# A change to a kernel

A Trainium2 kernel in raw Bass for eight cores. Each change is traced through the code before it is run; then its result is given, and at the end why.

## The inputs

From the reference program:

~~~python
D_MODEL = 1024
BATCH = 8
SEQ = 2048
DEPTH = 1
HEAD_DIM = 64
ATTN_GROUPS = ((128, 1), (512, 4), (2048, 16))
HEADS_PER_GROUP = 8
N_HEADS = HEADS_PER_GROUP * len(ATTN_GROUPS)
ATTN_WIDTH = N_HEADS * HEAD_DIM
ATTN_OUT = HEADS_PER_GROUP * HEAD_DIM
POOL_WINDOWS = (2, 4, 8, 16)
POOL_WIDTH = D_MODEL // 2
POOL_GROUP = POOL_WIDTH // len(POOL_WINDOWS)
D_FF = ((8 * D_MODEL // 3 + 255) // 256) * 256
ROPE_THETA = 10000.0
RMS_EPS = 1e-6
Q_BLOCK = 64
NEG_INF = -1e30
IN_SPLITS = (POOL_WIDTH, ATTN_WIDTH, ATTN_WIDTH, ATTN_WIDTH, D_MODEL, D_MODEL)
IN_WIDTH = sum(IN_SPLITS)
kernel_name = "hybrid_pool_dilated_attn_gated_encoder"
def setup_inputs(seed: int = 0) -> dict:
    key = jax.random.key(seed)
    ks = jax.random.split(key, 16)
    f32 = jnp.float32
    def w(k, shape, fan_in):
        return jax.random.normal(k, shape, f32) * (fan_in ** -0.5)
    def gain(k):
        return 1.0 + 0.05 * jax.random.normal(k, (DEPTH, D_MODEL), f32)
    return {
        "x": jax.random.normal(ks[0], (BATCH, SEQ, D_MODEL), f32),
        "norm_mix_pre": gain(ks[1]),
        "w_in": w(ks[2], (DEPTH, D_MODEL, IN_WIDTH), D_MODEL),
        "w_pool_grp": w(ks[3], (DEPTH, len(POOL_WINDOWS), POOL_GROUP, POOL_GROUP), POOL_GROUP),
        "pool_scale": 1.0 + 0.1 * jax.random.normal(ks[4], (DEPTH, POOL_WIDTH), f32),
        "w_pool_br": w(ks[5], (DEPTH, POOL_WIDTH, D_MODEL), POOL_WIDTH),
        "w_attn_br": w(ks[6], (DEPTH, ATTN_OUT, D_MODEL), ATTN_OUT),
        "w_out": w(ks[7], (DEPTH, D_MODEL, D_MODEL), D_MODEL),
        "norm_mix_post": gain(ks[8]),
        "norm_ffn_pre": gain(ks[9]),
        "w_ffn_gate": w(ks[10], (DEPTH, D_MODEL, D_FF), D_MODEL),
        "w_ffn_up": w(ks[11], (DEPTH, D_MODEL, D_FF), D_MODEL),
        "w_ffn_down": w(ks[12], (DEPTH, D_FF, D_MODEL), D_FF),
        "norm_ffn_post": gain(ks[13]),
    }
~~~

## The kernel

This version passes the check below. Parts that the changes do not touch are left out, as marked.

~~~python
import numpy as np
from contextlib import ExitStack
import concourse.bass as bass
import concourse.mybir as mybir
from concourse.bass_utils import run_bass_kernel_spmd
F32 = mybir.dt.float32
BF16 = mybir.dt.bfloat16
ALU = mybir.AluOpType
AF = mybir.ActivationFunctionType
S = 2048
D = 1024
NT = 16
# ... lines 13 to 17 left out
ARENA_WORDS = 52900
_CACHE = {}
class Tracker:
# ... lines 21 to 26 left out
        self.seen = {e: {} for e in self.q}
# ... lines 28 to 35 left out
    def _deps(self, reads, writes):
        deps = []
        for r in reads:
            t = self.lastw.get(r)
            if t:
                deps.append(t)
        for w in writes:
            t = self.lastw.get(w)
            if t:
                deps.append(t)
            deps.extend(self.readers.get(w, {}).items())
        return deps
    def _waits(self, eng, deps):
        need = {}
        for (s, v) in deps:
            if eng == "pe" and s == "pe":
                continue
            if s == "pe" and v > self.cnt["pe"]:
                raise AssertionError("wait on a future PE mark")
            if self.seen[eng].get(s, 0) < v:
                need[s] = max(need.get(s, 0), v)
        for s, v in need.items():
            self.seen[eng][s] = v
            sem = self.sem[s]
            self.log.append((eng, "wait", s, v))
            self.q[eng].append(lambda e, sem=sem, v=v: e.wait_ge(sem, v))
# ... lines 62 to 68 left out
    def op(self, eng, fn, reads=(), writes=(), mark=True):
        psr = tuple(r for r in reads if isinstance(r, tuple) and r[0] == "ps")
        if psr:
            writes = tuple(writes) + psr
        self._waits(eng, self._deps(reads, writes))
        if mark:
            self.cnt[eng] += 1
            sem = self.sem[eng]
            self.q[eng].append(lambda e, fn=fn, sem=sem: fn(e).then_inc(sem, 1))
            tok = (eng, self.cnt[eng])
        else:
            self.q[eng].append(lambda e, fn=fn: fn(e))
            tok = (eng, self.cnt[eng] + 1)
        self.log.append((eng, "op", tok, mark))
        self._record(tok, reads, writes)
    def dma(self, qeng, key, fn, reads=(), writes=()):
        if key not in self.sem:
            self._mk(key)
        self._waits(qeng, self._deps(reads, writes))
# ... lines 88 to 95 left out
    def inherit(self, new, old):
        got = {}
        for o in old:
            t = self.lastw.get(o)
            for s, v in ([t] if t else []) + list(self.readers.get(o, {}).items()):
                got[s] = max(got.get(s, 0), v)
        for n in new:
            d = self.readers.setdefault(n, {})
            for s, v in got.items():
                d[s] = max(d.get(s, 0), v)
    def barrier(self):
        deps = [(s, c) for s, c in self.cnt.items() if c > 0]
        for eng in self.q:
            self._waits(eng, deps)
def build_program(dbg=None, stop_after=99):
    nc = bass.Bass("TRN2", target_bir_lowering=False)
    def din(name, shape):
        return nc.dram_tensor(name, list(shape), F32, kind="ExternalInput").ap()
    x = din("x", (S, D))
    w_u = din("w_u", (128, 4096))
    w_qk = din("w_qk", (24, 128, 1024))
    w_v = din("w_v", (6, 128, 2048))
    w_gt = din("w_gt", (16, 128, 1024))
    w_pgrp = din("w_pgrp", (512, 128))
    pscale = din("pscale", (128, 4))
    w_pbr = din("w_pbr", (512, D))
    w_abr = din("w_abr", (512, D))
    w_out = din("w_out", (D, D))
    gains = din("gains", (4, D))
# ... lines 125 to 131 stand in the diff
    dbg_out = {}
    if dbg:
        for name, shape in dbg.items():
            dbg_out[name] = nc.dram_tensor("dbg_" + name, list(shape), F32, kind="ExternalOutput").ap()
    with ExitStack() as es:
        arena = es.enter_context(nc.sbuf_tensor("arena", [128, ARENA_WORDS], F32))
        ps = es.enter_context(nc.psum_tensor("ps", [128, 4096], F32))
        tk = Tracker(nc, es)
        _CACHE['tk'] = tk
        def f32v(off, n):
            return arena[:, off:off + n]
        def bfv(off, nwords):
            return arena[:, off:off + nwords].bitcast(BF16)
        def bank(k, n=1):
            return ps[:, k * 512:(k + n) * 512]
        def MM(out, lhsT, rhs, start=True, stop=True, reads=(), writes=(), mark=False, shared=False):
            if shared:
                tk.op("pe", lambda e: e.matmul(out, lhsT=lhsT, rhs=rhs, start=start, stop=stop, skip_group_check=True),
                      reads, writes, mark)
            else:
                tk.op("pe", lambda e: e.matmul(out, lhsT=lhsT, rhs=rhs, start=start, stop=stop), reads, writes, mark)
        def TR(out, in_, reads=(), writes=(), mark=False):
            tk.op("pe", lambda e: e.transpose(out, in_, ident), reads, writes, mark)
        def ACT(out, in_, func, reads=(), writes=(), scale=None, accum_out=None):
            kw = {}
            if scale is not None:
                kw["scale"] = scale
            if accum_out is not None:
                kw["accum_out"] = accum_out
            tk.op("act", lambda e: e.activation(out=out, in_=in_, func=func, **kw), reads, writes)
        def TT(out, in0, in1, op, reads=(), writes=(), eng="dve"):
            tk.op(eng, lambda e: e.tensor_tensor(out=out, in0=in0, in1=in1, op=op), reads, writes)
        def STT(out, in0, scalar, in1, op0, op1, reads=(), writes=()):
# ... lines 165 to 172 left out
        def VCOPY(out, in_, reads=(), writes=()):
            tk.op("dve", lambda e: e.tensor_copy(out=out, in_=in_), reads, writes)
        def RCP(out, in_, reads=(), writes=()):
            tk.op("dve", lambda e: e.reciprocal(out=out, in_=in_), reads, writes)
        def MEMSET(out, val, reads=(), writes=()):
            tk.op("dve", lambda e: e.memset(out, val), reads, writes)
        def DMA(qeng, key, out, in_, reads=(), writes=()):
            tk.dma(qeng, key, lambda e: e.dma_start(out=out, in_=in_), reads, writes)
        dump_n = [0]
        def DUMP(name, src, res):
            if name in dbg_out:
                tk.barrier()
                dst = dbg_out[name]
                DMA("pool", "c0", dst, src, reads=res, writes=("dbg" + name,))
                tk.barrier()
        O_HT = 0
        O_C1 = 8192
        O_SM = 13312
        A = 13824
        hT = bfv(O_HT, 8192).rearrange("p (c t) -> p c t", c=8)
# ... lines 193 to 197 left out
        O_V = A + 4096
        O_QK = A + 16384
        O_WR = A + 28672
        O_WV = A + 32768
        O_CS = A + 34816
        oattnT = bfv(A, 4096).rearrange("p (j t) -> p j t", j=4)
        mixedT = bfv(O_CS, 4096).rearrange("p (g t) -> p g t", g=4)
        stat_i = [0]
        epsb = stat[:, 120:121]
        MEMSET(epsb, EPS, writes=("epsb",))
        st1 = stat[:, 56:104].rearrange("p (k i) -> p k i", k=3)
        MEMSET(st1[:, 0, :], 0.0, writes=tuple(("st1", i) for i in range(NT)))
# ... lines 210 to 223 left out
        band = bfv(O_C1 + 4608, 320).rearrange("p (g x) -> p g x", g=4)
        icnt = f32v(O_SM + 128, 64).rearrange("p (g v t) -> p g v t", g=4, v=2)
        wgrp = [bfv(o_, 64) for o_ in (O_C1 + 4928, O_C1 + 4992, O_C1 + 5056, O_SM + 192)]
        DMA("sp", "c0", f32v(O_SM, 128), c_pk[:, 0:128], writes=("smbf",))
# ... lines 228 to 236 stand in the diff
                DMA("sp", "c1", psc, pscale, writes=("psc",))
                DMA("sp", "c1", f32v(O_SM + 128, 64), c_icnt.partition_broadcast(128), writes=("C1i",))
                tk.retoken("c1", ("C1b", "psc", "C1i"))
        wring = [bfv(O_WR + i * 512, 512).rearrange("p (c f) -> p c f", c=8) for i in range(8)]
        Wv = [bfv(O_WV + i * 1024, 1024).rearrange("p (c f) -> p c f", c=8) for i in range(2)]
        units = [(jp, g) for jp in range(4) for g in range(3)]
        def issue_qk(u):
            jp, g = units[u]
            fc = g * 4 + jp
            for m in range(2):
                s_ = (u % 4) * 2 + m
                DMA("pool", "w%d" % s_, wring[s_].rearrange("p c f -> p (c f)"), w_qk[m * 12 + fc], writes=(("wr", s_),))
        def issue_v(w):
            DMA("pool", "v%d" % (w % 2), Wv[w % 2].rearrange("p c f -> p (c f)"), w_v[w], writes=(("Wv", w % 2),))
        xring = [f32v(O_V + 6144 + i * 1024, 1024) for i in range(6)]
# ... lines 252 to 259 stand in the diff
            sl = i % 6
            r = ("st1", i)
            ACT(hbf[i % 3], xring[sl], AF.Square, reads=(("xr", sl), r), writes=(("hbf", i % 3), r), accum_out=st1[:, 0, i:i + 1])
            tk.op("act", lambda e: e.activation(out=st1[:, 1, i:i + 1], in_=st1[:, 0, i:i + 1], func=AF.Ln, bias=epsb, scale=1.0 / D),
                  (r, "epsb"), (r,))
            ACT(st1[:, 2, i:i + 1], st1[:, 1, i:i + 1], AF.Exp, reads=(r,), writes=(r,), scale=-0.5)
        def p1_s2(i):
            sl = i % 6
            STT(hbf[i % 3], xring[sl], st1[:, 2, i:i + 1], g0, ALU.mult, ALU.mult, reads=(("xr", sl), ("st1", i), "g0"),
                writes=(("hbf", i % 3),))
        def p1_s3(i):
# ... lines 271 to 273 left out
            for c in range(8):
                TR(pb[:, c, :], hb[:, c * 128:(c + 1) * 128], reads=(("hbf", i % 3), "smbf"), writes=(("ps", k),),
                   mark=(c == 7))
        def p1_s4(i):
            k = i % 2
            pb = bank(k).bitcast(BF16).rearrange("p (c t) -> p c t", c=8)
            VCOPY(hT[:, :, i * 128:(i + 1) * 128], pb, reads=(("ps", k),), writes=(("hT", i),))
# ... lines 281 to 283 left out
        def p1_iter(t):
            for stg in reversed(range(4)):
                if 0 <= t - stg < NT:
                    P1[stg](t - stg)
            if t + 5 < NT:
                p1_s1(t + 5)
        HT_ALL = tuple(("hT", i) for i in range(NT))
        DUMP("hT", hT[:, 0, :], HT_ALL)
        def _rest():
# ... lines 293 to 296 left out
            cosT = [f32v(O_CS + q_ * 1024, 512) for q_ in range(4)]
            sinT = [f32v(O_CS + q_ * 1024 + 512, 512) for q_ in range(4)]
            Wu = bfv(O_WV, 2048).rearrange("p (c f) -> p c f", c=8)
            Wpb = bfv(O_WV, 2048).rearrange("p (g d) -> p g d", g=4)
            u2 = [bfv(O_V + 6144 + i * 1024, 1024).rearrange("p (i f) -> p i f", i=NT) for i in range(2)]
            gT = [bfv(o_, 1024) for o_ in (O_V + 8192, O_QK + 2048)]
            QT = [bfv(O_QK + s_ * 3072, 1024) for s_ in range(4)]
            KT = [[bfv(O_QK + s_ * 3072 + 1024 + h_ * 1024, 1024) for h_ in range(2)] for s_ in range(4)]
            Vf = [bfv(O_V + s_ * 3072, 3072) for s_ in range(4)]
# ... lines 306 to 311 stand in the diff
                    tk.op("pool", lambda e, o_=KT[s_][h_][z, :]: e.memset(o_, 0.0), (), (("Kz", s_), "pms"))
            xr_old = tuple(("xr", i) for i in range(6))
            pbanks = [[2, 3, 4, 5, 6, 7]]
            pb_i = [0]
# ... lines 316 to 318 left out
            def issue_gates(dc):
                for i_ in range(2):
                    s_ = (2 * dc + i_) % 8
                    DMA("pool", "w%d" % s_, gring[s_].rearrange("p c f -> p (c f)"),
                        w_gt[i_ * 8 + dc], writes=(("wr", s_),))
            clock = [0.0]
            held = []
            def later(lag, fn, tag=None):
                held.append((clock[0] + lag, fn, tag))
                held.sort(key=lambda h_: h_[0])
# ... lines 329 to 331 left out
            def flush_R(lag=0.0):
                flush_held(clock[0])
                while pendR and pendR[0][5] + lag <= clock[0]:
                    k, q_, outs, res, _, _ = pendR.pop(0)
                    MM(bank(k), rotR, qs[q_], start=False, stop=True, reads=(("qs", q_), "smbf"), writes=(("ps", k),),
# ... lines 337 to 345 stand in the diff
                while any(p_[0] == k for p_ in pendR):
                    clock[0] = max(clock[0], pendR[0][5])
                    flush_R()
                return k
            def qk_step(u, m, tb, after=None):
                jp, g = units[u]
                slot = u % 4
                buf = QT[slot] if m == 0 else KT[slot]
                k = pbank()
                s_ = slot * 2 + m
                for c in range(8):
                    MM(bank(k), wring[s_][:, c, :], hT[:, c, tb * 512:(tb + 1) * 512], start=(c == 0), stop=(c == 7),
                       reads=(("wr", s_),) + HT_ALL[4 * tb:4 * tb + 4], writes=(("ps", k),), mark=(c == 7))
                    if c < 7:
                        yield 1.0
                q_ = qs_i[0] % 3
                qs_i[0] += 1
                tsl = slice(tb * 512, (tb + 1) * 512)
                TT(qs[q_], bank(k), sinT[tb], ALU.mult, reads=(("ps", k), ("cs", tb)), writes=(("qs", q_),))
                TT(bank(k), bank(k), cosT[tb], ALU.mult, reads=(("cs", tb),), writes=(("ps", k),))
                outs = []
                for h_ in range(2) if m == 1 else (None,):
                    pr = slice(0, 128) if h_ is None else slice(64 * h_, 64 * h_ + 64)
                    b_ = buf if h_ is None else buf[h_]
                    if m == 1 and g == 0:
                        outs.append((b_[pr, tsl], bank(k)[pr, :]))
                    elif m == 1 and g == 1:
                        outs.append((b_[pr, :].rearrange("p (c l) -> p c l", c=4)[:, :, tb * 128:(tb + 1) * 128],
                                     bank(k)[pr, :].rearrange("p (l c) -> p c l", c=4)))
                    else:
                        outs.append((b_[pr, :].rearrange("p (c b a) -> p c b a", c=4, b=4)[:, :, :, tb * 32:(tb + 1) * 32],
                                     bank(k)[pr, :].rearrange("p (a b c) -> p c b a", b=4, c=4)))
                made[("u", u)] = made.get(("u", u), 0) + 1
                pendR.append((k, q_, outs, ("QK", slot, m, tb), None, clock[0]))
                if m == 1 and tb == 3:
                    if u + 4 < 12:
                        issue_qk(u + 4)
                    else:
                        issue_gates(u - 8)
                yield 1.0
            def v_step(w, n2):
                half, g = divmod(w, 3)
                s_ = w % 4
                k = pbank()
                for n in (2 * n2, 2 * n2 + 1):
                    for c in range(8):
# ... lines 392 to 401 left out
                        MM(bank(k)[:, (n % 2) * 256:(n % 2 + 1) * 256], lh, Wv[w % 2][:, c, :], start=(c == 0),
                           stop=(c == 7), reads=(("Wv", w % 2),) + hr, writes=(("ps", k),),
                           mark=(c == 7 and n % 2 == 1), shared=True)
                        if c < 7 or n % 2 == 0:
                            yield 0.5
                ACT(Vf[s_].rearrange("p (q a x) -> p q a x", a=3, x=64)[:, n2 * 4:n2 * 4 + 4, 0:3:2, :],
                    bank(k).rearrange("p (q a x) -> p q a x", a=2, x=64), AF.Copy, reads=(("ps", k), ("Vone", s_)),
                    writes=(("V", s_, n2),))
# ... lines 410 to 412 left out
                if w == 5 and n2 == 7:
                    tk.inherit(("Wu",), (("Wv", 0), ("Wv", 1)))
                    DMA("pool", "w6", Wu.rearrange("p c f -> p (c f)"), w_u, writes=("Wu",))
                yield 0.5
# ... lines 417 to 427 left out
            def run(units_, source):
                goal = clock[0] + units_
                while clock[0] < goal:
# ... lines 431 to 435 left out
                    d_ = next(cur[0], None)
                    if d_ is None:
                        cur[0] = None
                        continue
# ... lines 440 to 461 stand in the diff
                yield 0.25
# ... lines 463 to 469 stand in the diff
                    i = 4 * tb + j
                    parts = [(0, 0, 128, 0)]
                    if i == 0:
                        parts = [(0, 0, 8, 128), (0, 8, 128, 8)]
                    if i == NT - 1:
                        parts = [(0, 120, 128, 136), (0, 0, 120, 0)]
                    if i > 0:
                        parts.append((-1, 0, 8, 144))
                    if i < NT - 1:
# ... lines 479 to 485 stand in the diff
                a0, a1 = (8 if tb == 0 else 0), (504 if tb == 3 else 512)
                tk.op("act", lambda e, o_=gT[g % 2][:, tb * 512 + a0:tb * 512 + a1], i_=bank(k)[:, a0:a1], m_=inv:
                      e.mul(out=o_, in_=i_, mul=m_), (("ps", k),), (("grp", g % 2, tb),))
                for v, c0 in ((0, 0),) if tb == 0 else (((1, 504),) if tb == 3 else ()):
                    TT(gT[g % 2][:, tb * 512 + c0:tb * 512 + c0 + 8], bank(k)[:, c0:c0 + 8], icnt[:, g, v, :], ALU.mult,
                       reads=(("ps", k), "C1i"), writes=(("grpE", g % 2, tb),))
                yield 0.1
            def grp_step(g, tb):
                if g == 0 and tb == 0:
                    assert all(j_[1] >= 1000 for j_ in todo)
                    flush_R(-1000.0)
                    tk.inherit(tuple(("mixT", g_, q_) for g_ in range(4) for q_ in range(4)), tuple(("cs", q_) for q_ in range(4)))
                k = pbank()
                MM(bank(k), wgrp[g], gT[g % 2][:, tb * 512:(tb + 1) * 512],
                   reads=(("grp", g % 2, tb), ("grpE", g % 2, tb), "wgrp"), writes=(("ps", k),), mark=True)
                TS(mixedT[:, g, tb * 512:(tb + 1) * 512], bank(k), psc[:, g:g + 1], None, ALU.mult,
                   reads=(("ps", k), "psc"), writes=(("mixT", g, tb),))
                yield 1.0
            issue_v(0)
            vones(0)
# ... lines 506 to 511 stand in the diff
                           [(4 * (n_ % 4) + 8, 1, n_, f_) for n_, f_ in enumerate(u_steps(0))])
            def pro(t):
                return ready.pop(0)[3] if ready and ready[0][0] <= t else None
            for t in range(NT + 4):
# ... lines 516 to 532 stand in the diff
            tk.inherit(tuple(("Vone", s_) for s_ in (2, 3)), xr_old)
            vones(2)
            vones(3)
            tk.inherit(tuple(("oat", j, hh) for j in range(4) for hh in range(2)),
                       tuple(("hbf", i) for i in range(3)) + ("g0",))
# ... lines 538 to 542 left out
            for jp in range(4):
                for hh in range(2):
                    for g in range(3):
                        gt = 4 if g == 2 else 2
                        for b in range(NT // gt):
# ... lines 548 to 550 left out
            pt_i = [0]
            live = {}
            def emit_S(i):
                jp, hh, g, tl = groups[i]
                slot = (jp * 3 + g) % 4
# ... lines 556 to 562 stand in the diff
                Qv = QT[slot].rearrange("p (c b a) -> p c b a", c=4, b=4)
                for m, n in enumerate(tl):
                    o_ = bank(k)[:, m * W:(m + 1) * W]
                    if g == 0:
                        a0 = qwin(0, n)
                        r_ = Qv[:, :, :, a0:a0 + 16]
                        o_ = o_.rearrange("p (c b a) -> p c b a", c=4, b=4)
                    elif g == 1:
                        a0 = qwin(1, n)
                        r_ = Qv[:, n // 4, :, a0:a0 + 64]
                        o_ = o_.rearrange("p (b a) -> p b a", b=4)
                    else:
                        r_ = Qv[:, n // 4, n % 4, :]
                    MM(o_, KT[slot][hh][:, n * 128:(n + 1) * 128], r_, reads=qk + (("Kz", slot),), writes=(("ps", k),), mark=(m == len(tl) - 1))
# ... lines 577 to 583 left out
                else:
                    nt = NT if g == 0 else 4
# ... lines 586 to 589 left out
            def emit_norm(jp, hh, c):
# ... lines 591 to 594 left out
                while any(h_[2] == d_ for h_ in held):
# ... lines 596 to 600 left out
            def emit_PV(i):
                jp, hh, g, tl = groups[i]
                w = (jp // 2) * 3 + g
                s_ = w % 4
# ... lines 605 to 610 left out
                W = 512 // len(tl)
                for m, n in enumerate(tl):
# ... lines 613 to 621 left out
                    elif g == 1:
                        a0 = qwin(1, n)
                        c = n // 4
                        MM(bank(c).rearrange("p (b a) -> p b a", b=4)[:, :, a0:a0 + 64], lh,
                           PT[p_][:, m * W:(m + 1) * W].rearrange("p (b a) -> p b a", b=4),
                           start=False, stop=False, reads=rd, writes=(("ps", c),), mark=lastm, shared=True)
                    else:
                        c = n // 4
                        MM(bank(c)[:, (n % 4) * 128:(n % 4 + 1) * 128], lh, PT[p_][:, m * W:(m + 1) * W],
                           start=False, stop=lastm, reads=rd, writes=(("ps", c),), mark=lastm, shared=True)
# ... lines 632 to 634 left out
            def add(steps, rel, due):
                for n_, s_ in enumerate(steps):
                    jobs.append([rel, due, len(jobs), s_, 8.0])
# ... lines 638 to 654 left out
            NSG = 8
            sg = [f32v(O_QK + 3072 + i * 512, 512) for i in range(NSG)]
            raw = set()
            gseq = [(dc, tb, i_) for dc in range(8) for tb in range(4) for i_ in range(2)]
            g_done = [0]
            def gslot(n):
                return n if n < NSG else (n - NSG) % 8
            def g_step(n, act):
# ... lines 663 to 671 stand in the diff
                       reads=(("wr", s_),) + HT_ALL[4 * tb:4 * tb + 4], writes=(("ps", k),), mark=(c == 7))
                    if c < 7:
                        yield 1.0
                if not act:
                    raw.add(n)
                ACT(sg[gslot(n)], bank(k), AF.Sigmoid if act else AF.Copy, reads=(("ps", k),), writes=(("sg", gslot(n)),))
                g_done[0] = n + 1
                yield 1.0
            def addp(rel, due, fn, units_):
                jobs.append([rel, due, len(jobs), fn, units_])
            def pj(fn, *a):
                return lambda: fn(*a)
            for q in range(4):
                addp(100, 1000, pj(u_step, 0, q), 8.0)
            for tb in range(4):
                addp(104, 1000, pj(band_step, 0, tb), 2.0)
                addp(104, 1000, pj(u_step, 1, tb), 8.0)
# ... lines 689 to 701 stand in the diff
                return 1.5 if i >= 14 and i % 20 in (17, 18, 19, 0) else 0.875
            def pace(i):
                if i < 14:
                    return 18.4
# ... lines 706 to 708 left out
                for r in [r_ for r_ in rels if r_ > i] + [NG]:
                    best = min(best, sum(j_[4] for j_ in todo if j_[0] < r) / sum(wt(q_) for q_ in range(i, r)))
                return max(best * wt(i), 2.0)
            Wab = bfv(O_QK, 2048).rearrange("p (j d) -> p j d", j=4)
# ... lines 713 to 718 left out
            for i in range(NG + 1):
# ... lines 720 to 726 left out
                    clock[0] = goal + 10.0
                    flush_R()
                if i + 1 < NG and (len(sbanks) == 1 or i + 1 not in live):
                    emit_S(i + 1)
# ... lines 731 to 737 stand in the diff
            yield
            msumT = bfv(O_V, 8192).rearrange("p (c t) -> p c t", c=8)
# ... lines 740 to 749 stand in the diff
            for j in range(3):
                DMA("sp", "c1", f32v(O_C1 + j * 1024, 1024), gains[j + 1:j + 2, :].partition_broadcast(128), writes=(("C1g", j),))
            tk.retoken("c1", tuple(("C1g", j) for j in range(3)))
            pbanks[0] = [4, 5, 6, 7]
            ab_i = [0]
            fring = [bfv(o_, 512).rearrange("p (c f) -> p c f", c=8)
                     for o_ in [A + 25600 + i * 512 for i in range(6)] + [A + 18432, A + 18944]]
            def issue_ffn(f):
                for i_, wsrc in enumerate((w_fg, w_fu)):
                    s_ = (2 * f + i_) % 8
                    DMA("pool", "f%d" % s_, fring[s_].rearrange("p c f -> p (c f)"), wsrc[f], writes=(("fr", s_),))
# ... lines 761 to 764 left out
            while g_done[0] < 7:
                for _ in g_step(g_done[0], False):
                    pass
            for idx in range(32):
                dc, tb = divmod(idx, 4)
                if tb == 0:
                    if dc == 0:
                        tk.inherit(("Wout",), v_old)
                        DMA("pool", "w10", Wout, w_out.rearrange("(c p) d -> p c d", p=128), writes=("Wout",))
# ... lines 774 to 782 stand in the diff
                while g_done[0] < min(2 * idx + 2 + LOOK, 64):
                    for _ in g_step(g_done[0], True):
                        pass
                kA, kB = [2 * (ab_i[0] % 2), 2 * (ab_i[0] % 2) + 1]
                ab_i[0] += 1
                for g in range(4):
                    MM(bank(kA), Wpb[:, g, dc * 128:(dc + 1) * 128], mixedT[:, g, tsl], start=(g == 0), stop=(g == 3),
                       reads=("Wpb", ("mixT", g, tb)), writes=(("ps", kA),), mark=(g == 3))
                for j in range(4):
                    oj = oattnT[:, j, :].rearrange("p (c b a) -> p c b a", c=4, b=4)[:, :, :, tb * 32:(tb + 1) * 32]
                    MM(bank(kB), Wab[:, j, dc * 128:(dc + 1) * 128], oj, start=(j == 0),
                       stop=(j == 3), reads=("Wab", ("oat", j, 0), ("oat", j, 1)), writes=(("ps", kB),),
                       mark=(j == 3))
                for o_, kk in ((0, kA), (1, kB)):
                    n = 2 * idx + o_
                    s_ = gslot(n)
                    t_ = n % 4
                    if n in raw:
                        ACT(sg[s_], sg[s_], AF.Sigmoid, reads=(("sg", s_),), writes=(("sg", s_),))
                    if o_ == 0:
                        TT(tt_[t_], bank(kk), sg[s_], ALU.mult, reads=(("ps", kk), ("sg", s_)), writes=(("tt", t_),))
                    else:
                        abc = lambda v_: v_.rearrange("p (a b c) -> p a b c", b=4, c=4)
                        TT(abc(tt_[t_]), bank(kk).rearrange("p (c b a) -> p a b c", c=4, b=4), abc(sg[s_]), ALU.mult,
                           reads=(("ps", kk), ("sg", s_)), writes=(("tt", t_),))
                TT(msumT[:, dc, tsl], tt_[(2 * idx) % 4], tt_[(2 * idx + 1) % 4], ALU.add,
                   reads=(("tt", (2 * idx) % 4), ("tt", (2 * idx + 1) % 4)), writes=(("ms", dc, tb),))
            DUMP("msumT", msumT[:, 0, :], tuple(("ms", 0, tb) for tb in range(4)))
            yield
# ... lines 812 to 819 left out
            h2T = hT
            op_old = tuple(("wr", i) for i in range(8)) + ("Wpb",) + tuple(("mixT", g, tb) for g in range(4) for tb in range(4))
            tk.inherit(tuple(("xr", i) for i in range(3)) + tuple(("tA", i) for i in range(2)) +
# ... lines 823 to 825 left out
            hid = [bfv(o_, 1024) for o_ in hid_off]
            sring = [f32v(O_C1 + 3072 + i * 512, 512) for i in range(4)]
            Wd = bfv(A + 4096, 11264).rearrange("p (f d) -> p f d", f=NF)
            tk.inherit(tuple(("hid", f, tb) for f in range(4) for tb in range(4)),
                       tuple(("oat", j, hh) for j in range(4) for hh in range(2)))
            tk.inherit(tuple(("hid", f, tb) for f in range(4, 12) for tb in range(4)),
                       ("Wab",) + tuple(("sg", i) for i in range(NSG)) + tuple(("tt", i) for i in range(4)))
            tk.inherit(tuple(("sr", i) for i in range(4)), ("C1m", "C1b", "wgrp") + tuple(("PT", i) for i in range(6)))
# ... lines 834 to 840 stand in the diff
                           start=(c == 0), stop=(c == 7), reads=(("ms", c, i // 4), "Wout"),
                           writes=(("ps", kb + half),), mark=(c == 7))
                ta = i % 2
                pres = (("ps", kb), ("ps", kb + 1))
                rs, rr = rstd_act(bank(kb, 2), pres, tileA[ta], (("tA", ta),))
                p4[i] = dict(rs=rs, rr=rr, kb=kb, ta=ta, tb=i % 3, sl=sl)
            def p4_x(i):
                DMA("sp", "x%d" % (i % 3), xring2[i % 3], x[i * 128:(i + 1) * 128, :], writes=(("xr", i % 3),))
            def p4_s2(i):
                d_ = p4[i]
                kb, ta, tb_, sl = d_["kb"], d_["ta"], d_["tb"], d_["sl"]
                pres = (("ps", kb), ("ps", kb + 1))
                STT(tileA[ta], bank(kb, 2), d_["rs"], g1, ALU.mult, ALU.mult, reads=pres + (d_["rr"], ("C1g", 0)),
                    writes=(("tA", ta),))
                TT(tileB[tb_], tileA[ta], xring2[sl], ALU.add, reads=(("tA", ta), ("xr", sl)), writes=(("tB", tb_),))
                DMA("sp", "ys%d" % (i % 3), y[i * 128:(i + 1) * 128, :], tileB[tb_], reads=(("tB", tb_),),
                    writes=(("y", i),))
                if i + 3 < NT:
                    p4_x(i + 3)
            def p4_s3(i):
                d_ = p4[i]
                tb_ = d_["tb"]
                d_["rs2"], d_["rr2"] = rstd_act(tileB[tb_], (("tB", tb_),), hbf2[i % 3], (("hbf", i % 3),))
            def p4_s4(i):
                d_ = p4[i]
                tb_ = d_["tb"]
                STT(hbf2[i % 3], tileB[tb_], d_["rs2"], g2, ALU.mult, ALU.mult, reads=(("tB", tb_), d_["rr2"], ("C1g", 1)),
                    writes=(("hbf", i % 3),))
            def p4_s5(i):
# ... lines 870 to 872 left out
                for c in range(8):
                    TR(pb[:, c, :], hb[:, c * 128:(c + 1) * 128], reads=(("hbf", i % 3), "smbf"), writes=(("ps", k),),
                       mark=(c == 7))
            def p4_s6(i):
# ... lines 877 to 879 left out
                ACT(h2T[:, :, i * 128:(i + 1) * 128], pb, AF.Copy, reads=(("ps", k),), writes=(("hT", i),))
# ... lines 881 to 887 left out
            def ffn(f, tb, early_=False):
                tsl = slice(tb * 512, (tb + 1) * 512)
                kA, kB = fbank(), fbank()
                for kk, i_ in ((kA, 0), (kB, 1)):
                    s_ = (2 * f + i_) % 8
                    for c in range(8):
                        MM(bank(kk), fring[s_][:, c, :], h2T[:, c, tsl], start=(c == 0), stop=(c == 7),
                           reads=(("fr", s_),) + HT_ALL[4 * tb:4 * tb + 4], writes=(("ps", kk),), mark=(c == 7))
                s0 = sr_i[0] % 4
                sr_i[0] += 1
                if early_:
# ... lines 899 to 901 left out
                    def fin():
# ... lines 903 to 907 left out
                    return fin
                ACT(sring[s0], bank(kA), AF.Silu, reads=(("ps", kA),), writes=(("sr", s0),))
                TT(hid[f][:, tsl], bank(kB), sring[s0], ALU.mult, reads=(("ps", kB), ("sr", s0)), writes=(("hid", f, tb),))
            for i in range(3):
                p4_x(i)
# ... lines 913 to 924 stand in the diff
                if t == NT + 1:
                    fbanks[0] = [2, 3, 0, 1, 6, 7]
                    fb_i[0] = 0
                if early and t >= 9 + 4 * early[0][1]:
                    fin[0] = ffn(*early.pop(0), True)
            if fin[0]:
                fin[0]()
            DUMP("h2T", h2T[:, 0, :], HT_ALL)
            yield
            tk.inherit(tuple(("Wdp", f) for f in range(4, 15)), ("Wout",) + tuple(("ms", dc, tb) for dc in range(8) for tb in range(4)))
            tk.inherit(tuple(("hid", f, tb) for f in range(12, NF) for tb in range(4)),
                       tuple(("xr", i) for i in range(3)) + tuple(("tA", i) for i in range(2)) +
# ... lines 937 to 944 left out
            for f in range(4, NF):
                if f < 15:
                    q_ = 2 * (f - 4)
                    DMA("pool", "wd", Wd[:, q_:q_ + 2, :], wd_src[:, q_:q_ + 2, :], writes=(("Wdp", f),))
# ... lines 949 to 954 left out
            yield
            xring3 = [f32v(O_HT + i * 1024, 1024) for i in range(4)]
            tile3 = [f32v(O_HT + 4096 + i * 1024, 1024) for i in range(4)]
            tk.inherit(tuple(("xr3", i) for i in range(4)) + tuple(("tile", i, q_) for i in range(4) for q_ in range(2)), HT_ALL)
            p5 = {}
            def p5_x(i):
                DMA("sp", "z%d" % (i % 4), xring3[i % 4], y[i * 128:(i + 1) * 128, :], reads=(("y", i),),
                    writes=(("xr3", i % 4),))
            HF = (slice(0, 512), slice(512, 1024))
            def p5_s1(i):
                kb = (i % 4) * 2
                t_, o_ = (2 * i) % 4, (2 * i + 1) % 4
# ... lines 967 to 976 left out
                    ACT(tile3[o_][:, HF[half]], bank(kb + half), AF.Square, reads=(("ps", kb + half), rst[half]),
                        writes=(("tile", o_, half), rst[half]), accum_out=st[:, half:half + 1])
                    if half == 0:
                        TS(st[:, 2:3], st[:, 0:1], 1.0 / D, EPS, ALU.mult, ALU.add, reads=(rst[0],), writes=(rst[2],))
                    TT(tile3[t_][:, HF[half]], bank(kb + half), g3[:, HF[half]], ALU.mult, reads=(("ps", kb + half), ("C1g", 2)),
                       writes=(("tile", t_, half),))
# ... lines 983 to 986 left out
            def p5_s2(i):
                d_ = p5.pop(i)
                t_, o_ = d_["t_"], d_["o_"]
# ... lines 990 to 995 left out
                    DMA("sp", "ys%d" % ((i + hs[0]) % 2), y[i * 128:(i + 1) * 128, h_], tile3[o_][:, h_], reads=ro,
                        writes=(("y", i, h_.start),))
# ... lines 998 to 1001 left out
            for t in range(NT + 1):
                if t >= 1:
                    p5_s2(t - 1)
                if t < NT:
                    p5_s1(t)
            yield
# ... lines 1008 to 1034 left out
        def _(e):
            for f_ in tk.q["sp"]:
                f_(e)
    return nc
def _constants():
    f32 = np.float32
    pos = np.arange(S, dtype=f32)
    pw = (10000.0 ** (np.arange(0, 64, 2, dtype=np.float64) / 64.0)).astype(f32)
    inv_freq = (f32(1.0) / pw).astype(f32)
    ang = (pos[:, None] * inv_freq[None, :]).astype(f32)
    cos = np.cos(ang).astype(f32)
# ... lines 1046 to 1052 stand in the diff
        if m % 64 < 32:
            rot[m + 32, m] = -1.0
        else:
            rot[m - 32, m] = 1.0
    i_ = np.arange(128)[:, None]
    c_ = np.arange(128)[None, :]
    band = np.zeros((128, 4, 160), f32)
    icnt = np.zeros((4, 2, 8), f32)
    for g, r in enumerate(POOL_R):
        diag = []
        for i in (0, 1, NT - 1):
            T = 128 * i + np.arange(128)
            cnt = (np.minimum(T + r + 1, S) - np.maximum(T - r, 0)).astype(f32)
            diag.append((np.abs(i_ - c_) <= r).astype(f32) - np.diag(cnt))
            if i == 0:
                icnt[g, 0, :] = 1.0 / cnt[0:8]
            if i == NT - 1:
# ... lines 1070 to 1073 left out
        band[:, g, 144:152] = (np.abs(i_ - 128 - c_) <= r)[:, 0:8]
        band[:, g, 152:160] = (np.abs(i_ + 128 - c_) <= r)[:, 120:128]
    ii = np.arange(128)[:, None, None, None]
    a16 = np.arange(16)[None, None, None, :]
    b4 = np.arange(4)[None, None, :, None]
    c4 = np.arange(4)[None, :, None, None]
    def m0(off):
        return (np.abs(ii - (16 * (a16 + off) + 4 * b4 + c4)) <= 64).astype(f32).reshape(128, 256)
    def m1(off):
        a64 = np.arange(64)[None, None, :]
        return (np.abs(ii[:, 0] - (4 * (a64 + off) + b4[:, 0].reshape(1, 4, 1))) <= 64).astype(f32).reshape(128, 256)
    m2 = (np.abs(i_ - c_) <= 64).astype(f32)
    c_mask = np.concatenate([m0(0), m0(-4), m0(-4), m0(-8), m1(0), m1(-16), m1(-16), m1(-32), m2, m2, m2, m2], axis=1)
    bits = np.concatenate([rot, ident, band.reshape(128, -1), c_mask], axis=1).astype(f32).view(np.uint32) >> 16
    c_pk = (bits[:, 0::2] | (bits[:, 1::2] << 16)).astype(np.uint32).view(f32)
    return dict(c_cs=c_cs, c_pk=c_pk, c_icnt=icnt.reshape(1, -1))
# ... lines 1090 to 1093 left out
def make_in_maps(inputs, n_cores=8):
# ... lines 1095 to 1100 left out
    shared = dict(
# ... lines 1102 to 1117 left out
    shared = {k_: f(v_) for k_, v_ in shared.items()}
# ... lines 1119 to 1125 left out
def kernel(**inputs):
    nc = _get_nc()
    in_maps = make_in_maps(inputs, 8)
    res = run_bass_kernel_spmd(nc, in_maps, core_ids=list(range(8)))
    out = np.stack([np.asarray(r["y"], dtype=np.float32) for r in res.results], axis=0)
    return out
~~~

## The check

Each version is built for the chip and then run in the instruction-level simulator with its race detector on. The run must end, and the outputs must be finite and agree with the reference within bounds. A version can fail by a data race, a semaphore race, a deadlock, NaN or inf, wrong values, a read of memory that it has not written, or a refusal by the build. The simulator fills memory that was never written with NaN and refuses most reads of bytes that still belong to an earlier tile. The race detector takes semaphore waits and drains, with what follows from them, as order. Queue order serves between TensorE's matmuls and transposes, except in the row-tile case below; on another engine it does not order a compute instruction's write after an earlier compute instruction's read, whatever the distance. It also counts as data races, when nothing orders them, two engines on one PSUM bank and 32-partition quadrant, reads included; two matmuls from different row tiles of one tiling mode into one bank and quadrant; and two Pool instructions in which different Q7 cores both read or both write the same 16 partitions, the cores being counted from each operand's start partition. A wait on an engine's compute instruction covers its earlier compute instructions. Most reads of SBUF or PSUM bytes last written under another tensor's name are refused, padding included.

## Change 1, to the kernel above

~~~diff
--- before.py
+++ after.py
@@ -125,7 +125,7 @@
     w_fg = din("w_fg", (NF, 128, 1024))
     w_fu = din("w_fu", (NF, 128, 1024))
     w_fd = din("w_fd", (DFF, D))
-    c_cs = din("c_cs", (128, 4096))
+    c_cs = din("c_cs", (32, 4096))
     c_pk = din("c_pk", (128, 1728))
     c_icnt = din("c_icnt", (1, 64))
     y = nc.dram_tensor("y", [S, D], F32, kind="ExternalOutput").ap()
@@ -228,9 +228,8 @@
         def after_x(i):
             if i == 0:
                 DMA("sp", "c2", g0, gains[0:1, :].partition_broadcast(128), writes=("g0",))
-            if i in (4, 7, 10, 13):
-                q_ = (i - 4) // 3
-                DMA("sp", "c4%d" % q_, f32v(O_CS + q_ * 1024, 1024), c_cs[:, q_ * 1024:(q_ + 1) * 1024], writes=(("cs", q_),))
+            if i == 3:
+                DMA("sp", "c4", arena[0:32, O_CS:O_CS + 4096], c_cs, writes=tuple(("cs", q_) for q_ in range(4)))
             if i == 15:
                 DMA("sp", "c5", f32v(O_C1, 1280), c_pk[:, 448:1728], writes=("C1m",))
                 DMA("sp", "c1", f32v(O_C1 + 4608, 320), c_pk[:, 128:448], writes=("C1b",))
@@ -252,8 +251,8 @@
         hbf = [bfv(A + i * 512, 512) for i in range(3)]
         def p1_s1(i):
             sl = i % 6
-            if i >= 2:
-                tk._waits("sp", tk._deps((("xr", (i - 2) % 6),), ()))
+            if i >= 3:
+                tk._waits("sp", tk._deps((("xr", (i - 3) % 6),), ()))
             DMA("sp", "x%d" % sl, xring[sl], x[i * 128:(i + 1) * 128, :], writes=(("xr", sl),))
             after_x(i)
         def p1_s1b(i):
@@ -306,6 +305,8 @@
             Vn = [v_.rearrange("p (n j x) -> p n j x", n=NT, j=2) for v_ in Vf]
             def vones(s_):
                 tk.op("pool", lambda e, o_=Vn[s_][:, :, :, 64:128]: e.memset(o_, 1.0), (), (("Vone", s_), "pms"))
+            def qk_res(s_):
+                return tuple(("QK", s_, m, tb) for m in range(3) for tb in range(4))
             def kzero(s_):
                 for h_ in range(2):
                     z = slice(64 - 64 * h_, 128 - 64 * h_)
@@ -337,9 +338,9 @@
                        mark=True, shared=True)
                     for n_, (dst, src) in enumerate(outs):
                         if n_ == 1 and made.get(("u", 1), 0):
-                            VCOPY(dst, src, reads=(("ps", k), ("Kz", res[1])), writes=(res,))
+                            VCOPY(dst, src, reads=(("ps", k), ("Kz", res[1])), writes=(("QK", res[1], 2, res[3]),))
                         else:
-                            ACT(dst, src, AF.Copy, reads=(("ps", k), ("Kz", res[1])), writes=(res,))
+                            ACT(dst, src, AF.Copy, reads=(("ps", k), ("Kz", res[1])), writes=(("QK", res[1], res[2] + n_, res[3]),))
             def pbank():
                 k = pbanks[0][pb_i[0] % len(pbanks[0])]
                 pb_i[0] += 1
@@ -440,22 +441,27 @@
                     clock[0] += d_
                     flush_R(RLAG)
                 return True
-            def u_step(g, q):
+            def u_step(g, q, mid=lambda: ()):
                 if g == 0 and q == 0:
-                    tk.inherit(tuple(("u", b_, q_) for b_ in range(2) for q_ in range(4)) +
+                    tk.inherit(tuple(("u", b_, q_) for b_ in range(2) for q_ in range(8)) +
                                tuple((n_, 0, q_) for n_ in ("grp", "grpE") for q_ in range(4)),
                                tuple(("V", 2, n2) for n2 in range(8)) + (("Vone", 2),))
-                k = pbank()
-                for j in range(4):
-                    i = 4 * q + j
-                    for c in range(8):
-                        MM(bank(k)[:, j * 128:(j + 1) * 128], hT[:, c, i * 128:(i + 1) * 128], Wu[:, c, g * 128:(g + 1) * 128],
-                           start=(c == 0), stop=(c == 7), reads=("Wu", ("hT", i)), writes=(("ps", k),),
-                           mark=(c == 7 and j == 3), shared=True)
-                        if c < 7 or j < 3:
-                            yield 0.25
-                VCOPY(u2[g % 2][:, 4 * q:4 * q + 4, :], bank(k).rearrange("p (i f) -> p i f", i=4), reads=(("ps", k),),
-                      writes=(("u", g % 2, q),))
+                for h_ in range(2):
+                    k = pbank()
+                    for j in range(2):
+                        i = 4 * q + 2 * h_ + j
+                        for c in range(8):
+                            MM(bank(k)[:, j * 128:(j + 1) * 128], hT[:, c, i * 128:(i + 1) * 128],
+                               Wu[:, c, g * 128:(g + 1) * 128], start=(c == 0), stop=(c == 7), reads=("Wu", ("hT", i)),
+                               writes=(("ps", k),), mark=(c == 7 and j == 1), shared=True)
+                            if c < 7 or j < 1:
+                                yield 0.25
+                    i = 4 * q + 2 * h_
+                    VCOPY(u2[g % 2][:, i:i + 2, :], bank(k)[:, 0:256].rearrange("p (i f) -> p i f", i=2), reads=(("ps", k),),
+                          writes=(("u", g % 2, 2 * q + h_),))
+                    if h_ == 0:
+                        yield from mid()
+                        yield 0.25
                 if g == 3 and q == 3:
                     tk.inherit(("Wpb",), ("Wu",))
                     DMA("pool", "w8", Wpb, w_pbr.rearrange("(g c) d -> c g d", c=128), writes=("Wpb",))
@@ -463,7 +469,7 @@
             def band_step(g, tb):
                 if g == 1 and tb == 0:
                     tk.inherit(tuple((n_, 1, q_) for n_ in ("grp", "grpE") for q_ in range(4)),
-                               tuple(("QK", 0, m, q_) for m in range(2) for q_ in range(4)) + (("Kz", 0),))
+                               qk_res(0) + (("Kz", 0),))
                 k = pbank()
                 bg = band[:, g, :]
                 for j in range(4):
@@ -479,7 +485,7 @@
                         parts.append((1, 120, 128, 152))
                     for n_, (e, a, b, o_) in enumerate(parts):
                         MM(bank(k)[:, j * 128 + a:j * 128 + b], u2[g % 2][:, i + e, :], bg[:, o_:o_ + b - a], start=(e == 0),
-                           stop=(n_ == len(parts) - 1), reads=(("u", g % 2, (i + e) // 4), "C1b"), writes=(("ps", k),),
+                           stop=(n_ == len(parts) - 1), reads=(("u", g % 2, (i + e) // 2), "C1b"), writes=(("ps", k),),
                            mark=(j == 3 and n_ == len(parts) - 1), shared=True)
                         yield 0.25 if b - a > 8 else 0.1
                 inv = 1.0 / (2 * POOL_R[g] + 1)
@@ -506,6 +512,11 @@
             kzero(0)
             tk._waits("pool", tk._deps((("xr", 1),), ()))
             issue_qk(0)
+            for q_ in range(4):
+                for n_ in (32, 64):
+                    src = arena[0:n_, O_CS + q_ * 1024:O_CS + (q_ + 1) * 1024]
+                    dst = arena[n_:2 * n_, O_CS + q_ * 1024:O_CS + (q_ + 1) * 1024]
+                    tk.op("pool", lambda e, o_=dst, i_=src: e.tensor_copy(out=o_, in_=i_), (("cs", q_),), (("cs", q_),))
             vones(1)
             kzero(1)
             ready = sorted([(2 * n2 + 5, 0, n2, f_) for n2, f_ in enumerate(w_steps(0))] +
@@ -516,17 +527,17 @@
                 p1_iter(t)
                 clock[0] += 2.0
                 run(9.0, lambda: pro(t))
-                if t == 10:
+                if t == 15:
+                    tk._waits("pool", tk._deps((("xr", 14 % 6),), ()))
                     issue_v(1)
                     issue_qk(1)
-                if t == 13:
+                    kzero(2)
+                    kzero(3)
+                    issue_qk(2)
                     for g in range(4):
                         DMA("pool", "w7", wgrp[g], w_pgrp[g * 128:(g + 1) * 128, :], writes=(("wgrp", g),))
                     tk.lastw["wgrp"] = ("w7", tk.cnt["w7"])
-                    issue_qk(2)
-                    kzero(2)
                     issue_qk(3)
-                    kzero(3)
             run(1000.0, lambda: pro(100))
             pbanks[0] = [5, 6, 7]
             sbanks = [4]
@@ -556,7 +567,7 @@
                 k = sbanks[sc_i[0] % len(sbanks)]
                 sc_i[0] += 1
                 W = 512 // len(tl)
-                qk = tuple(("QK", slot, m, tb) for m in range(2) for tb in range(4))
+                qk = qk_res(slot)
                 need(("u", jp * 3 + g), i)
                 if any(p_[3] in qk for p_ in pendR):
                     flush_R(-1000.0)
@@ -663,9 +674,9 @@
                 dc, tb, i_ = gseq[n]
                 s_ = (2 * dc + i_) % 8
                 if n == 0:
-                    tk.inherit(tuple(("sg", q_) for q_ in range(6)), tuple(("QK", 1, m, q_) for m in range(2) for q_ in range(4)))
+                    tk.inherit(tuple(("sg", q_) for q_ in range(6)), qk_res(1))
                 if n == 6:
-                    tk.inherit(tuple(("sg", q_) for q_ in (6, 7)), tuple(("QK", 2, m, q_) for m in range(2) for q_ in range(4)))
+                    tk.inherit(tuple(("sg", q_) for q_ in (6, 7)), qk_res(2))
                 k = pbank()
                 for c in range(8):
                     MM(bank(k), gring[s_][:, c, :], hT[:, c, tb * 512:(tb + 1) * 512], start=(c == 0), stop=(c == 7),
@@ -689,13 +700,13 @@
             for g in range(1, 4):
                 for tb in range(4):
                     addp(134, 1000, pj(grp_step, g - 1, tb), 1.0)
-                    addp(134, 1000, pj(band_step, g, tb), 2.0)
                     if g < 3:
-                        addp(134, 1000, pj(u_step, g + 1, tb), 8.0)
+                        addp(134, 1000, pj(u_step, g + 1, tb, pj(band_step, g, tb)), 10.0)
+                    else:
+                        addp(149, 1000, pj(g_step, tb, False), 8.0)
+                        addp(134, 1000, pj(band_step, g, tb), 2.0)
             for tb in range(4):
                 addp(134, 1000, pj(grp_step, 3, tb), 1.0)
-            for n in range(4):
-                addp(149, 1001, pj(g_step, n, False), 8.0)
             todo = sorted(jobs, key=lambda j_: (j_[1], j_[2]))
             rels = sorted(set(j_[0] for j_ in jobs))
             def wt(i):
@@ -731,7 +742,7 @@
                 for q_ in pv_at.get(i, ()):
                     emit_PV(q_)
                 if i == 122:
-                    tk.inherit(("Wab",), tuple(("QK", 0, m, tb) for m in range(2) for tb in range(4)))
+                    tk.inherit(("Wab",), qk_res(0))
                     DMA("pool", "w9", Wab, w_abr.rearrange("(j p) d -> p j d", p=128), writes=("Wab",))
             flush_held(1e9)
             DUMP("oattnT", oattnT[0:64, 0, :], (("oat", 0, 0),))
@@ -740,10 +751,10 @@
             Wout = bfv(O_V + 8192, 4096).rearrange("p (c d) -> p c d", c=8)
             tt_ = [f32v(O_QK + 7168 + i * 512, 512) for i in range(4)]
             v_old = (tuple(("V", s_, n2) for s_ in range(4) for n2 in range(8)) + tuple(("Vone", s_) for s_ in range(4)) +
-                     tuple(("u", b_, q_) for b_ in range(2) for q_ in range(4)) +
+                     tuple(("u", b_, q_) for b_ in range(2) for q_ in range(8)) +
                      tuple((n_, b_, q_) for n_ in ("grp", "grpE") for b_ in range(2) for q_ in range(4)))
             tk.inherit(tuple(("ms", dc, tb) for dc in range(8) for tb in range(4)), v_old)
-            tk.inherit(tuple(("tt", i) for i in range(4)), tuple(("QK", 2, m, tb) for m in range(2) for tb in range(4)))
+            tk.inherit(tuple(("tt", i) for i in range(4)), qk_res(2))
             tk.inherit(tuple(("C1g", j) for j in range(3)),
                        ("C1m",) + tuple(("qs", i) for i in range(3)) + tuple(("den", i) for i in range(2)) +
                        tuple(("PT", i) for i in range(6)))
@@ -774,9 +785,9 @@
                     if dc >= 1 and dc + 3 < 8:
                         issue_gates(dc + 3)
                     if dc == 4:
-                        tk.inherit((("fr", 6), ("fr", 7)), tuple((n_, 1, q_) for n_ in ("grp", "grpE") for q_ in range(4)) + tuple(("QK", 0, m, tb_) for m in range(2) for tb_ in range(4)))
+                        tk.inherit((("fr", 6), ("fr", 7)), tuple((n_, 1, q_) for n_ in ("grp", "grpE") for q_ in range(4)) + qk_res(0))
                         tk.inherit(tuple(("fr", i) for i in range(6)),
-                                   tuple(("QK", 3, m, tb_) for m in range(2) for tb_ in range(4)))
+                                   qk_res(3))
                     if dc >= 4:
                         issue_ffn(dc - 4)
                 tsl = slice(tb * 512, (tb + 1) * 512)
@@ -834,7 +845,7 @@
             p4 = {}
             def p4_s1(i):
                 sl = i % 3
-                kb = (i % 2) * 2
+                kb = (0, 2, 6)[i % 3] if i < 8 else (i % 2) * 2
                 for half in range(2):
                     for c in range(8):
                         MM(bank(kb + half), msumT[:, c, i * 128:(i + 1) * 128], Wout[:, c, half * 512:(half + 1) * 512],
@@ -913,12 +924,15 @@
             early = [(f, tb) for tb in range(4) for f in range(4)]
             fin = [None]
             for t in range(NT + 5):
-                if fin[0]:
+                if fin[0] and t < NT:
                     fin[0]()
                     fin[0] = None
                 for stg, fn in reversed(list(enumerate((p4_s1, p4_s2, p4_s3, p4_s4, p4_s5, p4_s6)))):
                     if 0 <= t - stg < NT:
                         fn(t - stg)
+                if fin[0]:
+                    fin[0]()
+                    fin[0] = None
                 if t == NT:
                     fbanks[0] = [0, 1, 6, 7]
                     fb_i[0] = 0
@@ -1046,7 +1060,7 @@
     sin = np.sin(ang).astype(f32)
     p = np.arange(128)
     j = (p % 64) % 32
-    c_cs = np.stack([cos[:, j].T.reshape(128, 4, 512), sin[:, j].T.reshape(128, 4, 512)], axis=2).reshape(128, 4096).astype(f32)
+    c_cs = np.stack([cos.T.reshape(32, 4, 512), sin.T.reshape(32, 4, 512)], axis=2).reshape(32, 4096).astype(f32)
     ident = np.eye(128, dtype=f32)
     rot = np.zeros((128, 128), f32)
     for m in range(128):
~~~

### Trace

1. Hunks in order.
- `c_cs` becomes (32, 4096).
- `after_x`: four cs loads on "c40".."c43" become one DMA on "c4" at i == 3 into `arena[0:32, O_CS:O_CS + 4096]`, writing ("cs", 0..3).
- `p1_s1`: the SP throttle waits on x tile i-3 instead of i-2.
- `qk_res(s_)`: ("QK", s_, m, tb) for m in 0..2.
- `flush_R`: Q writes m=0, K head 0 writes m=1, K head 1 writes m=2.
- `u_step`: two banks of 256 columns, names ("u", b, 0..7), `mid()` between the halves.
- `band_step`: inherit through `qk_res(0)`; reads ("u", g % 2, (i + e) // 2).
- Prologue: eight new Pool `tensor_copy`, partitions 0:32 to 32:64, then 0:64 to 64:128, per q_.
- Prologue loop: Pool work of t == 10 and t == 13 moves to t == 15.
- `emit_S` and six inherits use `qk_res`.
- Jobs: `band_step(g, tb)` runs inside `u_step(g + 1, tb)`; `g_step(0..3)` interleaved at g == 3.
- `p4_s1`: banks (0, 2, 6) for i < 8; `fin` runs after the stages when t >= NT.
- `_constants`: 32-row table.

2. Are the cs values right? `cos.T` is (32, 2048); stacking gives (32, 4, 2, 512), the old layout. The old row was `(p % 64) % 32`, which equals p % 32. Copy n_=32 fills partitions 32..63 from 0..31, and copy n_=64 fills 64..127 from 0..63. The contents match. Operands are fp32 SBUF on Pool, which is legal memory for that engine.

3. Are the copies ordered with their data? Each does `reads ("cs", q_)`, `writes ("cs", q_)`. `_waits` skips a same-engine dependency only under `if eng == "pe" and s == "pe"`. With base Pool count N before the loop, the tokens run N+1..N+8.
- q_=0, n_=32: waits on "c4" (the single DMA).
- q_=0, n_=64: lastw ("cs", 0) is (pool, N+1), so Pool waits for N+1.
- q_=1, n_=32: lastw ("cs", 1) is the "c4" token, already in `seen`; no reader is recorded. No wait is emitted.
- q_=1, n_=64: waits for N+3, which covers N+2.
- q_=2 and q_=3 repeat this; N+4/N+5 and N+6/N+7 have no wait between them.
The cross-core read after write inside one q_ is closed by those waits. This assumes `p1_s1(3)` is issued before the prologue; `p1_iter` issues only t+5 and up, so tiles 0..4 come from lines 281 to 283, which are left out.

4. Do the unordered pairs N+2/N+3, N+4/N+5, N+6/N+7 fall under the Q7 rule? The check counts cores from each operand's start partition.
- N+2 reads 0..63: core 0 on 0-15, core 1 on 16-31, and so on. It writes 64..127: cores 0..3 on 64-79, 80-95, 96-111, 112-127.
- N+3 reads 0..31 with cores 0 and 1, the same cores as N+2 on those partitions. It writes 32..63.
Reads share partitions with identical cores, and the writes cover disjoint partitions. Columns differ between q_ values, so no bytes overlap. These pairs are clean.

5. Neighbours before the copies. `vones(0)` writes `Vn[0][:, ...]`, start partition 0, core k on partitions 16k..16k+15. `kzero(0)` writes z = 64:128 for h_=0 (cores 0..3 on 64..127), then 0:64 for h_=1. Every memset writes "pms", so each waits for the previous memset: call them P1 (vones), P2, P3. When P3 is issued, Pool has waited for P2, which covers P1. Then come `tk._waits("pool", ... ("xr", 1))` and the `issue_qk(0)` DMAs, whose waits are on DMA semaphores. Copy N+1 waits on "c4" only, so is P3 ordered before it? It is not. P3 writes partitions 0..63 from start 0: core 2 on 32-47 and core 3 on 48-63. Copy N+1 writes 32..63 from start 32: core 0 on 32-47 and core 1 on 48-63. Different cores write the same 16 partitions in two Pool instructions with no Pool semaphore between them. "c4" follows SP's wait on x tile 0, and "x1" is a DMA; neither descends from P3. The Trainium skill, "GPSIMD Engine Reference", states that consecutive Pool instructions are no barrier between cores. That pair matches the listed data race.

6. Neighbours after the copies. The last copy N+8 writes 64..127 with cores 0..3. `vones(1)` follows and writes all 128 partitions from start 0, so cores 4..7 write 64..127. Its dependencies are ("Vone", 1) and "pms". lastw "pms" is P3, at or below N, and Pool has already waited for N+7. No wait on N+8 is emitted. A second pair of the same kind follows: different cores on partitions 64-79 through 112-127, unordered.

7. Is the instruction buildable? The copies read from start 0 and write from start 32 or 64. The Trainium skill does not say whether a Pool `tensor_copy` may shift partitions this way; the check's own wording counts cores per operand start, which presumes such operands exist. A refusal stays possible and unproven.

8. QK names. Writes: Q gives res[2] + 0 = 0; K n_=0 gives 1; K n_=1 gives 2 on either branch. `emit_S` reads all twelve names, and `p_[3] in qk` still matches the stored ("QK", slot, m, tb). The two K copies read bank k from ACT and DVE; `op` promotes ("ps", k) reads to writes, which serialises them. Slot reuse: readers are recorded under all twelve names, so the next writer waits.

9. u and band. `u_step(g, q)` writes ("u", b, 2q + h_) for tiles 4q+2h_, +1, and tile i+e maps to (i+e)//2; for i=5, e=-1 that is name 2, tiles 4 and 5. `band_step(g, tb)` reads u2[g % 2] while `u_step(g + 1, tb)` writes the other buffer, and `u_step(g, 3)` ended in the previous round. The first half's `VCOPY` is issued before `mid()` takes a new bank. `grp_step(g - 1, tb)` still precedes. `g_step(0)` has rel 149 as before and sits in todo at due 1000, which satisfies `j_[1] >= 1000`. How rel gates the queue is in left-out lines.

10. t == 15 block. `p1_s1(14)` was issued at t = 9, so ("xr", 2) names tile 14. `kzero(2)` and `kzero(3)` chain through "pms". The "wgrp" token is set after the fourth DMA on "w7". Consumers wait through ("wr", s_) and ("Kz", s_).

11. p4 banks. i = 0..7 use 0, 2, 6, 0, 2, 6, 0, 2; i = 8 uses 0. Bank pair 6,7 is last used at i = 5 and read by `p4_s2(5)` at t = 6. The early `ffn` starts at t = 9, and the ("ps", k) names order any reuse. The initial `fbanks` and the banks of `p4_s5` are left out.

12. Weighing. Data and values hold in steps 2, 3 and 8 to 11. The new Pool copies leave two unordered pairs with different Q7 cores writing the same partitions: `kzero(0)`'s second memset against the first copy, and the last copy against `vones(1)`. Both lack a wait on every schedule, and the first is met in the prologue. A build refusal of the partition-shifting copy would come earlier but is only possible. The forecast is a data race reported at the first copy.

Verdict before the run: it fails with a data race (chance of passing: 22 in 100).

### Result

The version failed with a data race.

~~~text
RaceCondition: Serialization hazard (Pool instruction with Q7 core 2 writing SBUF partitions 32-47 then Pool instruction with Q7 core 0 writing SBUF partitions 32-47): the earlier instruction is Pool instruction #8 and engine Pool is only synchronized with Pool instructions through #7 when the current instruction issues; two Q7 cores both reading, or both writing, the same 16 SBUF partitions at the same time can corrupt data and hang the Pool engine (seen on trn2 hardware). Make the Pool engine wait for the earlier instruction's completion before it issues the current one.
Earlier instruction:
I-11932 :  PL Memset out=[dt.bfloat16@arena_set+64512:[[105800, 64], [1, 2048]]] mode=Const constant=0  update:S[pool]++1
Current instruction:
I-11937 :  PL TensorCopy out=[dt.float32@arena_set+1741440:[[52900, 32], [1, 1024]]] in=[dt.float32@arena_set+48640:[[52900, 32], [1, 1024]]]  update:S[pool]++1
~~~

## Trying a fix

Step 5 found this pair: Pool instruction #8 is `kzero(0)`'s second memset, core 2 on partitions 32-47, and the current `TensorCopy` is the first cs copy, core 0 there. Naming "pms" in every copy supplies this wait and closes step 6's pair with `vones(1)` too.

~~~diff
--- before.py
+++ after.py
@@ -517,5 +517,5 @@
                     src = arena[0:n_, O_CS + q_ * 1024:O_CS + (q_ + 1) * 1024]
                     dst = arena[n_:2 * n_, O_CS + q_ * 1024:O_CS + (q_ + 1) * 1024]
-                    tk.op("pool", lambda e, o_=dst, i_=src: e.tensor_copy(out=o_, in_=i_), (("cs", q_),), (("cs", q_),))
+                    tk.op("pool", lambda e, o_=dst, i_=src: e.tensor_copy(out=o_, in_=i_), (("cs", q_),), (("cs", q_), "pms"))
             vones(1)
             kzero(1)
~~~

Each copy becomes a writer of "pms", so the first waits for `kzero(0)`, each later one for the copy before it, and `vones(1)` for the last. All waits point backwards on Pool, so they add no cycle, and no memory is added. The risk is a second fault hidden by this early stop, in the interleaved band steps, the moved `t == 15` work or the p4 banks; the printed names appear to order those. Chance of passing: 77 in 100.

The patched version passed the check.

The run confirms that the "pms" chain removes the reported race and that no other fault was hidden behind it in the simulator; the patched version was not run on a chip. The patch cures the fault with real waits. It also orders the three neighbouring copy pairs that step 4 found clean, which the rule did not require. By the printed code, naming "pms" only in the first and the last copy would also close both pairs; that narrower patch was not run.

## Why change 1 failed

The check's rule decides: two Pool instructions with no wait between them may not have different cores both reading, or both writing, the same 16 partitions, whatever the columns. Here both write. The Trainium skill, "GPSIMD Engine Reference", states that consecutive Pool instructions are no barrier between cores. Before the change, the Pool compute instructions printed here were memsets that all write "pms", and that chain protected them. The message reports corruption and hangs seen on trn2 hardware.

The trace in hindsight. Step 5 decided it. The failing run also settles step 7: the partition-shifting copy builds. Step 6's second pair was not reached, since that run stopped at the first copy; the patched version orders that pair as well. Step 3's assumption about left-out lines is supported by the patched version, in which the same copies follow the "c4" load and the run passes. Steps 9 and 11 rested partly on left-out lines (rel gating, the initial `fbanks`, the `p4_s5` banks); the patched version keeps those changes and passes in the simulator.

To carry over. When a change adds a Pool compute instruction, count its Q7 cores from each operand's start partition and compare them with those of the Pool instructions before and after it. Where different cores would both read, or both write, the same 16 partitions, a semaphore wait or an explicit drain is needed between the two instructions, even where no bytes overlap. If existing Pool instructions share a serialising token such as "pms", naming it in the new one is one way to get such a wait.
